# A change to a kernel

A Trainium2 kernel in raw Bass. Each change is traced through the code before it is run; then its result is given, and at the end why.

## The inputs

From the reference program:

~~~python
D_MODEL = 2048
BATCH = 1
SEQ = 256
DEPTH = 1
DEC_BATCH = 8
DEC_SEQ = 1
PAST_LEN = 256
PAGE_SIZE = 128
N_META = 16
SB_HEADS = 16
SB_HEAD_DIM = 64
D_ATTN = SB_HEADS * SB_HEAD_DIM
SB_SCALE = SB_HEAD_DIM ** -0.5
SB_BIAS_INIT = -7.0
Q_BLOCK = 128
D_CONV = D_MODEL // 2
CONV_WIDTH = 31
PEER_HEADS = 8
PEER_N_KEYS = 128
PEER_N_EXPERTS = PEER_N_KEYS * PEER_N_KEYS
PEER_QUERY_DIM = 256
PEER_HALF = PEER_QUERY_DIM // 2
PEER_TOPK = 16
PEER_TOKEN_CHUNK = 128
IN_COLS = 3 * D_ATTN + 2 * D_CONV + 2 * D_MODEL
SPLITS = (D_ATTN, 2 * D_ATTN, 3 * D_ATTN, 3 * D_ATTN + 2 * D_CONV, 3 * D_ATTN + 2 * D_CONV + D_MODEL)
RMS_EPS = 1e-6
LN_EPS = 1e-5
kernel_name = "hybrid_stickbreak_conformer_peer_step"
_drawn_inputs = setup_inputs
def setup_inputs(seed: int = 0) -> dict:
    key = jax.random.key(seed)
    ks = jax.random.split(key, 24)
    n_pages = PAST_LEN // PAGE_SIZE
    n_used = DEC_BATCH * n_pages
    n_pool = n_used + (n_used + 3) // 4
    f32 = jnp.float32
    def nrm(k, shape, scale):
        return jax.random.normal(k, shape, f32) * scale
    page_table = jax.random.permutation(ks[0], n_pool)[:n_used].reshape(DEC_BATCH, n_pages).astype(jnp.int32)
    return {
        'x_prompt': nrm(ks[1], (BATCH, SEQ, D_MODEL), 1.0),
        'x_sample': nrm(ks[2], (DEC_BATCH, DEC_SEQ, D_MODEL), 1.0),
        'cache_k': nrm(ks[3], (DEPTH, n_pool, PAGE_SIZE, SB_HEADS, SB_HEAD_DIM), 1.0),
        'cache_v': nrm(ks[4], (DEPTH, n_pool, PAGE_SIZE, SB_HEADS, SB_HEAD_DIM), 1.0),
        'state_conv': nrm(ks[5], (DEPTH, DEC_BATCH, CONV_WIDTH - 1, D_CONV), 0.5),
        'page_table': page_table,
        'meta_tokens': nrm(ks[6], (N_META, D_MODEL), 1.0),
        'norm_mix_g': 1.0 + nrm(ks[7], (DEPTH, D_MODEL), 0.02),
        'w_in': nrm(ks[8], (DEPTH, D_MODEL, IN_COLS), D_MODEL ** -0.5),
        'sb_bias': SB_BIAS_INIT + nrm(ks[22], (DEPTH, SB_HEADS), 0.1),
        'w_dw': nrm(ks[9], (DEPTH, CONV_WIDTH, D_CONV), CONV_WIDTH ** -0.5),
        'b_dw': nrm(ks[10], (DEPTH, D_CONV), 0.02),
        'conv_ln_g': 1.0 + nrm(ks[11], (DEPTH, D_CONV), 0.02),
        'conv_ln_b': nrm(ks[12], (DEPTH, D_CONV), 0.02),
        'w_branch_attn': nrm(ks[13], (DEPTH, D_ATTN, D_MODEL), D_ATTN ** -0.5),
        'w_branch_conv': nrm(ks[14], (DEPTH, D_CONV, D_MODEL), D_CONV ** -0.5),
        'w_out': nrm(ks[15], (DEPTH, D_MODEL, D_MODEL), D_MODEL ** -0.5),
        'norm_ffn_g': 1.0 + nrm(ks[16], (DEPTH, D_MODEL), 0.02),
        'w_query': nrm(ks[17], (DEPTH, D_MODEL, PEER_HEADS * PEER_QUERY_DIM), D_MODEL ** -0.5),
        'sub_keys': nrm(ks[18], (DEPTH, 2, PEER_N_KEYS, PEER_HALF), PEER_HALF ** -0.5),
        'expert_u': nrm(ks[19], (DEPTH, PEER_N_EXPERTS, D_MODEL), D_MODEL ** -0.5),
        'expert_v': nrm(ks[20], (DEPTH, PEER_N_EXPERTS, D_MODEL), 0.5 * PEER_HEADS ** -0.5),
        'norm_final_g': 1.0 + nrm(ks[21], (D_MODEL,), 0.02),
    }
def setup_inputs(seed=0):
    import zlib
    import numpy as np
    out = dict(_drawn_inputs(seed))
    spreads = {}
    factors = {'cache_k': 3.058,
     'cache_v': 2.873,
     'sb_bias': 8.0,
     'b_dw': 3.749,
     'conv_ln_g': 4.952,
     'conv_ln_b': 5.439,
     'w_branch_attn': 2.854,
     'norm_ffn_g': 4.301,
     'norm_final_g': 2.759}
    for name, (base, spread) in spreads.items():
        noise = np.random.default_rng([zlib.crc32(name.encode()), seed]).standard_normal(out[name].shape)
        drawn = base * np.exp(spread * noise) if base else spread * noise
        out[name] = __import__('jax').numpy.asarray(drawn.astype(out[name].dtype))
    for name, factor in factors.items():
        out[name] = (out[name] * factor).astype(out[name].dtype)
    return out
~~~

## The kernel

This version passes the check below. Parts that the changes do not touch are left out, as marked.

~~~python
from contextlib import ExitStack
import concourse.bass as bass
from concourse import mybir
F32 = mybir.dt.float32
F32R = mybir.dt.float32r
U32 = mybir.dt.uint32
I32 = mybir.dt.int32
ACT = mybir.ActivationFunctionType
ALU = mybir.AluOpType
AX_X = mybir.AxisListType.X
P = 128
D = 2048
KD = D // P
SEQ, DEC, META = 256, 8, 16
LIVE = SEQ + DEC
NT = LIVE + META
# ... lines 17 to 26 left out
HALF = 8
QT = HALF // 2
RAW, SPLIT = 4, 4
AHEAD = 3
# ... lines 31 to 35 left out
PAIR_QRY = PAIR_OUT + T_QRY // 2
PAIR_U = PAIR_QRY + NK // 2
HEAD_SPLITS = 28
# ... lines 39 to 43 left out
TT, RT = 3, 2
# ... lines 45 to 54 left out
def program(nc, ctx, weights, xT, gains, u_tiles, expert_v, v_rows, cache_k, cache_v, stateT, page_table, sb_bias,
# ... lines 56 to 65 left out
    raw = place("raw", 0, [P, RAW, HALF, P])
    hi = [place(f"hi{s}", at["raw"] + 2048 * s, [P, QT, P], F32R) for s in range(SPLIT)]
    lo = [place(f"lo{s}", at["hi3"] + 2048 * s, [P, QT, P], F32R) for s in range(SPLIT)]
# ... lines 69 to 71 left out
    gain = place("gain", at["iota"], [P, 3, KD])
# ... lines 73 to 96 left out
    X = 38400
    assert early <= X
    gates = place("gates", X, [P, 2 * KD, LIVE])
    h2 = [place("h2_hi", X, [P, KD, LIVE], F32R), place("h2_lo", X + 16896, [P, KD, LIVE], F32R)]
    Y = X + 33792
    x = place("x", Y, [P, KD, NT])
# ... lines 103 to 109 left out
    Z = at["tmp"]
    h = [place("h_hi", Z, [P, KD, NT], F32R), place("h_lo", Z + 17920, [P, KD, NT], F32R)]
# ... lines 112 to 117 left out
    sqs = place("sqs", Z + 17920, [P, KD, NT])
# ... lines 119 to 157 left out
    mx = [place("mx_hi", QK + 33792, [P, KD, LIVE], F32R), place("mx_lo", QK + 50688, [P, KD, LIVE], F32R)]
# ... lines 159 to 165 left out
    raw2 = [place("raw2_hi", QK, [P, KD, LIVE], F32R), place("raw2_lo", QK + 16896, [P, KD, LIVE], F32R)]
# ... lines 167 to 202 left out
    x2 = place("x2", X, [P, KD, LIVE])
# ... lines 204 to 212 left out
    ps = ctx.enter_context(nc.psum_tensor("ps", [P, 8, 512], F32))
# ... lines 214 to 219 left out
    x2_dram = nc.dram_tensor("x2_spill", [P, KD, LIVE], F32, kind="Internal").ap()
    def sem(name):
        return ctx.enter_context(nc.semaphore(name))
    raw_in = [[sem(f"raw_in{s}_{r}") for r in range(2)] for s in range(RAW)]
# ... lines 224 to 231 left out
    def vwait(dve):
        dve.wait_ge(vec_step, steps["vec"])
    a_halves = weights
    def load_half(sp, c, s, src):
        for r in range(2):
            sp.wait_ge(hi_done, 2 * c + r + 1)
            sp.wait_ge(lo_done, 2 * c + r + 1)
            sp.dma_start(raw[:, s, QT * r:QT * r + QT].rearrange("p a b -> p (a b)"),
                         src[:, QT * P * r:QT * P * (r + 1)]).then_inc(raw_in[s][r], 16)
    def raw_quarter(k):
        return raw[:, k // 2 % RAW, QT * (k % 2):QT * (k % 2) + QT]
    def split_hi(act, q0, k):
        act.wait_ge(raw_in[k // 2 % RAW][k % 2], 2 * q0 + 16 * (k // (2 * RAW)) + 16)
        act.wait_ge(mm_done, q0 + k + 1)
        nc.scalar.copy(hi[k % SPLIT][:], raw_quarter(k)).then_inc(hi_done, 1)
    def split_lo(dve, q0, k):
        dve.wait_ge(hi_done, q0 + k + 2 * RAW + 1)
        dve.wait_ge(mm_done, q0 + k + 1)
        nc.vector.tensor_tensor(lo[k % SPLIT][:], raw_quarter(k), hi[k % SPLIT][:].bitcast(F32),
# ... lines 251 to 259 stand in the diff
        pe.wait_ge(lo_done, q0 + k + 2 * RAW + 1)
        for j in range(QT):
            m = pe.matmul(out, lo[k % SPLIT][:, j], rhs[0][:, first + j, 0:n], start=False,
                          stop=stop and j == QT - 1)
        m.then_inc(mm_done, 1)
    def pe_tile(pe, i, b, rhs, n, bank=None):
        for r in range(4):
            quarter_products(pe, 8 * i, 4 * b + r, ps[:, b if bank is None else bank, 0:n], rhs, QT * r, n,
                             r == 0, r == 3)
    def pe_pairs(pe, first, last, rhs, n):
        with pe.Fori(first, last) as i:
            for b in range(2):
                pe.wait_ge(tile_free[b], i + 1)
                pe_tile(pe, i, b, rhs, n)
    def four(split, eng, i, b):
        for k in range(4 * b + AHEAD, 4 * b + AHEAD + 4):
            split(eng, 8 * i, k)
    def act_pairs(act, first, last, even, odd):
        with act.Fori(first, last) as i:
            for b, read in ((0, even), (1, odd)):
                four(split_hi, act, i, b)
                if read:
                    tile_done(act, i, b)
# ... lines 283 to 285 left out
    CALL = (None, 0, KC, KC + KD)
    CALL_N = KD
# ... lines 288 to 300 left out
    def dve_rstd(dve, n, rt, rs, tp, nth, dim, e, at_bank=7):
        dve.wait_ge(root_ready, nth)
        vchain(nc.vector.tensor_scalar(tp[:, 0:n], ps[:, at_bank, 0:n], 1.0 / dim, eps[:, e:e + 1], ALU.mult, ALU.add))
        vchain(nc.vector.scalar_tensor_tensor(out=rs[:, 0:n], in0=rt[:, 0:n], scalar=-0.5, in1=rt[:, 0:n],
                                              op0=ALU.mult, op1=ALU.mult))
        vwait(dve)
        vchain(nc.vector.tensor_tensor(rs[:, 0:n], rs[:, 0:n], tp[:, 0:n], ALU.mult))
        vwait(dve)
        vchain(nc.vector.scalar_tensor_tensor(out=rs[:, 0:n], in0=rs[:, 0:n], scalar=1.5, in1=rt[:, 0:n],
                                              op0=ALU.add, op1=ALU.mult))
        vwait(dve)
    def norm_scaled(src, slots, s, j, g, rs, n):
        nc.vector.scalar_tensor_tensor(out=slots[:, s, 0:n], in0=src[:, j, 0:n],
                                       scalar=gain[:, g, j:j + 1] if isinstance(j, int) else gain[:, g, bass.ds(j, 1)],
                                       in1=rs[:, 0:n], op0=ALU.mult, op1=ALU.mult).then_inc(norm_ready, 1)
# ... lines 316 to 322 left out
    def pe_tile_follow(pe, i, b, rhs, n, ready, count):
        for r in range(4):
            pe.wait_ge(ready, count + QT * (r + 1))
            quarter_products(pe, 8 * i, 4 * b + r, ps[:, b, 0:n], rhs, QT * r, n, r == 0, r == 3)
    zeros_made, w_zeroed = sem("zeros_made"), sem("w_zeroed")
    x_in = [sem(f"x_in{c}") for c in range(4)]
    gain_in, vec_in, const_ready = sem("gain_in"), sem("vec_in"), sem("const_ready")
    raw_h_hi, raw_h_lo = sem("raw_h_hi"), sem("raw_h_lo")
    fill0, glu_done = sem("fill0"), sem("glu_done")
    x_sq_dve = sem("x_sq_dve")
# ... lines 333 to 380 left out
    tap_at.update({t: TAPS_DONE + n for n, t in enumerate(rest)})
    TAPS_LEFT = len(rest)
    TAPS_IN = 3 * [7, 6, 6, 4, 4, 4, 6, 7] + [8, 8, 7, 5, 4, 4, 6, 2]
    STATE_AT = [1, 4, 6, 9, 12, 14, 17, 20]
    assert sum(TAPS_IN) >= TAPS_LEFT and len(STATE_AT) == KC
    ZCOLS = [slice(0, (ZW + ZM) // 2), slice((ZW + ZM) // 2, ZW + ZM)]
    def slot(i):
        return 2 * (i % 2) + i // 2
    def main_of(t, i):
        return t[:, 256 * slot(i):256 * slot(i) + 256]
    def last_of(t, i):
        return t[:, 1024 + P * slot(i):1024 + P * slot(i) + P]
    def main_bank(i):
        return ps[:, 2 + i % 2, 256 * (i // 2):256 * (i // 2) + 256]
    def last_bank(i):
        return ps[:, 4 + 2 * (i % 2), P * (i // 2):P * (i // 2) + P]
    def taps_of(t):
        ends = [min(TAPS_LEFT, sum(TAPS_IN[:n])) for n in (t, t + 1)]
        return range(*ends)
    with nc.Block() as block:
# ... lines 401 to 415 stand in the diff
            def stream(first, last):
                with sp.Fori(first, last) as i:
                    for s in range(RAW):
                        load_half(sp, 4 * i + s, s, a_halves[4 * i + s])
            stream(1, PAIR_V + 2)
            for b in range(2):
                sp.wait_ge(tile_free[b], PAIR_V + 1)
            sp.dma_start(kvT.rearrange("(j p) t -> p j t", p=P), qkv[:, KA:3 * KA, :]).then_inc(kv_done, 16)
            stream(PAIR_V + 2, PAIR_GLU + 2)
            sp.wait_ge(conv_done, 3 * KC)
            sp.dma_start(conv_p.rearrange("(j p) t -> p j t", p=P), cv[:, :, META + SEQ:]).then_inc(kv_done, 16)
            stream(PAIR_GLU + 2, PAIR_IN - 1)
            sp.wait_ge(st_new, 1)
            sp.dma_start(conv_s.rearrange("p j b t -> p (j b t)"), st[:, 1:KC * DEC * PADC + 1]).then_inc(kv_done, 16)
            stream(PAIR_IN - 1, PAIR_IN + 1)
            sp.wait_ge(kv_done, 16 * 3)
        @block.gpsimd
        def _(pool):
            pool.sem_inc(tile_free[0], 1)
# ... lines 435 to 499 left out
            pool.wait_ge(tile_free[1], PAIR_V + 1)
            for n in range(4):
                pool.wait_ge(page_in[n], 16 * 5)
            for r in range(2):
                for odd in range(2):
                    c = 2 * META * odd + META * r
                    pool.wait_ge(bd_ready, 4 + 2 * r + odd)
                    nc.gpsimd.tensor_copy(
                        kvbd[HD * r:HD * r + HD].rearrange("p (j o) c -> p j o c", o=2)[:, :, odd, c:c + META],
                        qkv[HD * r:HD * r + HD, KA:3 * KA].rearrange("p (j o) t -> p j o t", o=2)[:, :, odd, LIVE:NT])\
                        .then_inc(bd_ready, 1)
            pool.wait_ge(bd_ready, 8)
            for n in range(NP + 4, 2 * NP):
                pool.wait_ge(page_used, n // 4 * 4)
                page(n)
            pool.wait_ge(st_free, 1)
            nc.gpsimd.tensor_copy(st[:, PADC:PADC + KC * DEC * PADC].rearrange("p (q t) -> p q t", t=PADC)[:, :, 0],
                                  stn[:].rearrange("p j b -> p (j b)")).then_inc(st_new, 1)
        @block.scalar
        def _(act):
            act.sem_inc(hi_done, 2 * RAW)
            act.wait_ge(fill0, 3)
            nc.scalar.activation(root[:, 0:2], eps[:], ACT.Copy, scale=1.0)
            act.wait_ge(gain_in, 16)
# ... lines 524 to 535 stand in the diff
                return f
            def glu_gate(i):
                act.wait_ge(glu_done, i - PAIR_V + 1)
                nc.scalar.activation(sg[:], ps[:, 0, 0:NT], ACT.Sigmoid).then_inc(tile_free[0], 1)
            def gate_out(i, b):
                nc.scalar.copy(gates[:, 2 * (i - PAIR_GLU) + b, :], ps[:, b, 0:LIVE]).then_inc(tile_free[b], 1)
            def hi_one(t, r):
                split_hi(act, 8 * (PAIR_GLU + t // 2), 4 * (t % 2) + AHEAD + r)
            def zero_cells(m):
                act.wait_ge(zeros_made, 1)
                act.dma_start(w_dram[ZERO_N * m:ZERO_N * m + ZERO_N].rearrange("n p t -> p n t"),
                              spread(zeros[:], 1, ZERO_N)).then_inc(w_zeroed, 16)
            def out(t):
                tile_done(act, PAIR_GLU + t // 2, t % 2)
                gate_out(PAIR_GLU + t // 2, t % 2)
                if t % 2:
                    zero_cells(t // 2)
            def gate_tile(t):
                for r in range(4):
                    hi_one(t, r)
                out(t)
            def keep_z(g):
                act.wait_ge(z_ready, 2 * (g + 1))
                for i in (0, 2, 1, 3):
                    nc.scalar.activation(main_of(z, i), main_bank(i), ACT.Identity,
                                         bias=bias[:, GH * g + i:GH * g + i + 1]).then_inc(z_kept, 1)
                act.wait_ge(last_ready, 2 * (g + 1))
                for i in (0, 2, 1, 3):
                    nc.scalar.activation(last_of(z, i), last_bank(i), ACT.Identity,
                                         bias=bias[:, GH * g + i:GH * g + i + 1]).then_inc(z_kept, 1)
            def abs_z(g):
                act.wait_ge(z_masked, 3 * (g + 1))
                nc.scalar.activation(e[:], z[:], ACT.Abs).then_inc(abs_done, 1)
            def exp_z(g):
                act.wait_ge(abs_done, g + 1)
                nc.scalar.activation(e[:], e[:], ACT.Exp, scale=-1.0).then_inc(e_done, 1)
            def ln_z(g):
                act.wait_ge(e_done, g + 1)
                nc.scalar.activation(e[:], e[:], ACT.Ln, bias=1.0).then_inc(ln_done, 1)
# ... lines 575 to 588 stand in the diff
                    if j is not None:
                        norm_hi_part(act, h, work, j % 4, j, j, NT)
            act_pairs(act, PAIR_Q, PAIR_V, copy_out(0), copy_out(1))
            for i in range(PAIR_V, PAIR_GLU):
                for r in range(4):
                    split_hi(act, 8 * i, AHEAD + r)
                    if i == PAIR_SOFT and r == 3:
                        act.wait_ge(d_vec, 1)
                        nc.scalar.activation(ed[:], zd[:], ACT.Abs).then_inc(d_act, 1)
                tile_done(act, i, 0)
                glu_gate(i)
                for r in range(4):
                    split_hi(act, 8 * i, 4 + AHEAD + r)
                    if i == PAIR_SOFT and r == 0:
                        act.wait_ge(d_act, 1)
                        nc.scalar.activation(ed[:], ed[:], ACT.Exp, scale=-1.0).then_inc(d_act, 1)
                    if i == PAIR_SOFT and r == 2:
                        act.wait_ge(d_act, 2)
                        nc.scalar.activation(ed[:], ed[:], ACT.Ln, bias=1.0).then_inc(d_act, 1)
                    if i == PAIR_PAGES and r == 0:
# ... lines 609 to 653 left out
                if g == NG - 1:
                    act.wait_ge(z_ready, 2 * NG)
                    act.wait_ge(last_ready, 2 * NG)
                    act.wait_ge(zm_ready, NG)
                    act.wait_ge(o_done, 3)
                    act.wait_ge(d_vec, 3)
                    nc.scalar.copy(at_p[0][:, 0:KA // 2], attn[:, 0:KA // 2]).then_inc(at_hi, 1)
                gate_tile(t + 6)
                for r in range(4):
                    hi_one(t + 7, r)
                if g == NG - 1:
                    act.wait_ge(o_done, NG + 1)
                    nc.scalar.copy(at_p[0][:, KA // 2:KA], attn[:, KA // 2:KA]).then_inc(at_hi, 1)
                out(t + 7)
        @block.tensor
        def _(pe):
            pe.sem_inc(o_done, 1)
            pe.sem_inc(mm_done, SPLIT)
            pe.wait_ge(fill0, 3)
# ... lines 673 to 680 stand in the diff
                    pe.wait_ge(x_sum, 3)
                    for j in range(QT):
                        m = pe.matmul(ps[:, 7, 0:NT], ones[:], sqs[:, j, :], start=j == 0, stop=j == QT - 1)
                    m.then_inc(sum_ready, 1)
            pe_tile(pe, 1, 1, h2, LIVE, 3)
            pe_pairs(pe, 2, PAIR_Q, h2, LIVE)
            pe.wait_ge(tile_free[0], PAIR_Q + 1)
            pe_tile_follow(pe, PAIR_Q, 0, h, NT, norm_lo, 0)
            pe.wait_ge(tile_free[1], PAIR_Q + 1)
            pe.wait_ge(const_ready, 10 + KC)
            for j in range(KA):
                m = pe.transpose(ps[0:DEC, 2 + j // 4, P * (j % 4):P * (j % 4) + P], qkv[:, j, SEQ:LIVE], ident[:])
            m.then_inc(q_tr, 1)
            pe_tile(pe, PAIR_Q, 1, h, NT)
            pe_pairs(pe, PAIR_Q + 1, PAIR_V, h, NT)
            def gate_tile(t):
                pe.wait_ge(tile_free[t % 2], PAIR_GLU + t // 2 + 1)
                pe_tile(pe, PAIR_GLU + t // 2, t % 2, h, LIVE)
            def head(g, i):
# ... lines 700 to 729 left out
            def suffix_sums(g):
                parts = sp_hi, sp_lo
                pe.wait_ge(sp_parts, 3 * (g + 1))
                for b in range(2):
                    o = ps[:, 2 + b, :]
                    last = o.rearrange("p (i c) -> p i c", i=2)[:, :, P:256]
                    for n in range(2):
                        pe.matmul(o, neg_tri_r[:], parts[n][:, 512 * b:512 * b + 512], start=n == 0, stop=False)
                    for n in range(2):
                        pe.matmul(last, neg_ones_r[:],
# ... lines 740 to 791 left out
            for i in range(PAIR_V, PAIR_GLU):
                for b in range(2):
                    pe.wait_ge(tile_free[b], i + 1)
                    pe_tile(pe, i, b, h, NT)
# ... lines 796 to 798 left out
                    pe.wait_ge(d_act, 5)
                if PAIR_PAGES <= i < PAIR_PAGES + 4:
                    page_outputs(i - PAIR_PAGES)
            pe.wait_ge(pick_done, 2)
            pick_heads()
            pe.wait_ge(bd_ready, 8)
            values(0)
            scores(0)
            for t in range(GATE_TILES):
                gate_tile(t)
                if t in T_AFTER:
                    suffix_sums(T_AFTER.index(t))
                if t in O_AFTER:
                    if t == O_AFTER[0]:
                        pe.wait_ge(d_vec, 3)
                    outputs(O_AFTER.index(t))
                if t in Z_AFTER:
                    values(Z_AFTER.index(t))
                    scores(Z_AFTER.index(t))
        @block.vector
        def _(dve):
            dve.sem_inc(lo_done, 2 * RAW)
# ... lines 821 to 836 stand in the diff
                    .then_inc(tile_free[t % 2], 1)
            def add_squares(into, more, squares, sums):
                dve.wait_ge(x_sq, squares)
                if sums:
# ... lines 841 to 859 stand in the diff
                        q_out(0)
                        q_out(1)
                        q_out(2)
                    j = norm_at(step)
                    if j is not None:
                        if j >= 4:
                            dve.wait_ge(norm_lo, j - 3)
                            dve.wait_ge(norm_hi, j - 3)
                        norm_scaled(x, work, j % 4, j, 0, rstd, NT)
                    j = norm_at(step - 2)
                    if j is not None:
                        norm_lo_part(dve, h, work, j % 4, j, j, NT)
                if t > 2:
                    q_out(t)
            dve.wait_ge(vec_in, 16 * 5)
            dve.wait_ge(part_ready, 1)
            vchain(nc.vector.tensor_copy(page_f[:], pages[:]))
            vwait(dve)
            nc.vector.tensor_scalar(rows[:], page_f[:], float(P), part[:, 0:1], ALU.mult,
                                    ALU.add).then_inc(rows_ready, 1)
            four(split_lo, dve, PAIR_Q, 0)
            dve.wait_ge(q_tr, 1)
            nc.vector.tensor_copy(q8[:], ps[0:DEC, 2:4, :].rearrange("p a b -> p (a b)")).then_inc(q8_done, 1)
            four(split_lo, dve, PAIR_Q, 1)
# ... lines 884 to 889 left out
            def page_products(b, g):
# ... lines 891 to 894 left out
                nc.vector.tensor_tensor(prod[:], ring[:, 2 * (b % 2) + g, :], qb[b % 2][:], ALU.mult)\
# ... lines 896 to 900 left out
            def page_heads():
                dve.wait_ge(page_used, 2 * NP)
                nc.vector.tensor_tensor(vm[:].rearrange("p (h d) -> p h d", h=HEADS),
                                        ps[:, 2:4, :].rearrange("p a (h d) -> p (a h) d", d=HD),
                                        spread(mk16[:], 2, HD), ALU.mult).then_inc(vm_ready, 1)
            def glu_out(c):
                i = PAIR_V + c
                tile_done(dve, i, 1)
                dve.wait_ge(tile_free[0], i + 2)
                nc.vector.tensor_tensor(cv[:, c, PADC + META:], ps[:, 1, 0:SEQ], sg[:, 0:SEQ], ALU.mult)\
                    .then_inc(conv_done, 1)
                nc.vector.tensor_tensor(cv[:, c, PADC:PADC + META], ps[:, 1, LIVE:NT], sg[:, LIVE:NT], ALU.mult)\
                    .then_inc(conv_done, 1)
                nc.vector.tensor_tensor(stn[:, c, :], ps[:, 1, SEQ:LIVE], sg[:, SEQ:LIVE], ALU.mult)\
# ... lines 915 to 918 left out
            def first_tap(c):
                nc.vector.tensor_scalar(yc[:, c, 0:SEQ], cv[:, c, META:META + SEQ], dw[:, c, 0:1],
                                        cvec[:, 0, c:c + 1], ALU.mult, ALU.add).then_inc(tap_done, 1)
            def tap(j, k):
                return nc.vector.scalar_tensor_tensor(out=yc[:, j, 0:SEQ], in0=cv[:, j, k + META:k + META + SEQ],
                                                      scalar=dw[:, j, k:k + 1], in1=yc[:, j, 0:SEQ],
                                                      op0=ALU.mult, op1=ALU.add)
# ... lines 926 to 934 left out
            for i in range(PAIR_K, PAIR_GLU):
                b = i - PAIR_K
                for k in range(8):
                    split_lo(dve, 8 * i, AHEAD + k)
                    if b < DEC and k % 4 == 3:
                        page_products(b, k // 4)
                    last = 2 * b + k // 4 - 1
                    if 0 <= last < NP and k % 4 == 1:
                        page_sums(last // PAGES, last % PAGES)
# ... lines 944 to 953 left out
                    if i == PAIR_SOFT + 1 and k == 4:
# ... lines 955 to 959 left out
                        vchain(nc.vector.tensor_tensor(bm4[:], bias[0:GH * META].rearrange("p (g i) -> p g i", i=GH),
                                                       spread(m16[:], 1, NG), ALU.mult))
# ... lines 962 to 974 left out
            def lo_one(t, r):
                split_lo(dve, 8 * (PAIR_GLU + t // 2), 4 * (t % 2) + AHEAD + r)
# ... lines 977 to 982 left out
            def state_conv(js):
                for j in js:
                    old = st[:, DEC * PADC * j:DEC * PADC * (j + 1)].rearrange("p (b t) -> p b t", t=PADC)
                    vchain(nc.vector.tensor_tensor(stp[:], old, spread(dw[:, j, 0:PADC], 1, DEC), ALU.mult))
# ... lines 987 to 989 left out
            def state_newest():
                dve.sem_inc(st_free, 1)
                for j in range(KC):
                    vchain(nc.vector.scalar_tensor_tensor(out=yc[:, j, SEQ:LIVE], in0=stn[:, j, :],
                                                          scalar=dw[:, j, PADC:TAPS], in1=yc[:, j, SEQ:LIVE],
                                                          op0=ALU.mult, op1=ALU.add))
# ... lines 996 to 1105 left out
    def mid_sync(sp):
        sp.dma_start(x[:], xT).then_inc(x_back, 16)
        def stream(first, last):
            with sp.Fori(first, last) as i:
                for s in range(RAW):
                    load_half(sp, 4 * i + s, s, a_halves[4 * i + s])
# ... lines 1112 to 1115 left out
        sp.wait_ge(x2_done, KD)
        sp.dma_start(x2_dram, x[:, :, 0:LIVE]).then_inc(spill_done, 16)
        stream(PAIR_OUT + 1, PAIR_QRY)
        for s in range(RAW):
            load_half(sp, 4 * PAIR_QRY + s, s, u_tiles[s])
        sp.wait_ge(spill_done, 16)
    def mid_gpsimd(pool):
# ... lines 1123 to 1133 left out
        with pool.Fori(0, KD // 2) as i:
# ... lines 1135 to 1139 left out
    def mid_scalar(act):
# ... lines 1141 to 1144 left out
        for m in range(32):
            split_hi(act, 8 * (PAIR_IN + m // 8), m % 8 + AHEAD)
# ... lines 1147 to 1167 left out
        with act.Fori(PAIR_CV, PAIR_BR) as i:
            for b in range(2):
                four(split_hi, act, i, b)
# ... lines 1171 to 1173 left out
        with act.Fori(PAIR_BR, PAIR_OUT) as i:
            for b in range(2):
                four(split_hi, act, i, b)
# ... lines 1177 to 1185 left out
        four(split_hi, act, PAIR_OUT, 0)
        split_hi(act, 8 * PAIR_OUT, 4 + AHEAD)
        act_root(act, root2, 3, D, 0, LIVE)
        for k in range(1, 4):
            split_hi(act, 8 * PAIR_OUT, 4 + AHEAD + k)
            if k < 3:
                norm_hi_part(act, h2, work2, k - 1, k - 1, CALL_N + k - 1, LIVE)
        with act.Fori(PAIR_OUT + 1, PAIR_QRY) as i:
            for b in range(2):
                j = 2 * (i - PAIR_OUT) + b
                for k in range(4):
                    split_hi(act, 8 * i, 4 * b + AHEAD + k)
                    if k == 0:
                        norm_hi_part(act, h2, work2, b, j, CALL_N + j, LIVE)
    def mid_tensor(pe):
        def branch_tile(i, b, rhs):
            for r in range(4):
                quarter_products(pe, 8 * i, 4 * b + r, ps[:, 2 * b + r // 2, 0:LIVE], rhs,
                                 QT * (r % 2), LIVE, r % 2 == 0, r % 2 == 1)
# ... lines 1205 to 1222 left out
        pe_tile_follow(pe, PAIR_BR, 0, mx, LIVE, mx_lo, 0)
        pe.wait_ge(tile_free[1], PAIR_BR + 1)
        pe_tile(pe, PAIR_BR, 1, mx, LIVE)
# ... lines 1226 to 1235 left out
        pe_tile_follow(pe, PAIR_OUT, 0, raw2, LIVE, raw2_lo, 0)
        pe_sum(pe, acc2, CALL[2], KD, LIVE)
        def query_tile(i, b, at=3):
            pe.wait_ge(tile_free[b], i + 1)
            for r in range(4):
                if r == at:
                    scores(i if b else i - 1, 1 - b)
                quarter_products(pe, 8 * i, 4 * b + r, ps[:, b, 0:LIVE], raw2, QT * r, LIVE, r == 0, r == 3)
# ... lines 1244 to 1248 left out
        pe.wait_ge(norm_lo, CALL_N + KD)
        pe.wait_ge(tile_free[0], PAIR_QRY + 1)
        for r in range(4):
            if r == 2:
                scores(PAIR_QRY - 1, 1)
            quarter_products(pe, 8 * PAIR_QRY, r, ps[:, 0, 0:LIVE], h2, QT * r, LIVE, r == 0, r == 3)
# ... lines 1255 to 1259 left out
    def mid_vector(dve):
        for m in range(32):
            n = m // 4
            split_lo(dve, 8 * (PAIR_IN + m // 8), m % 8 + AHEAD)
            if m == 4:
                dve.wait_ge(mu_ready, 1)
            if 4 <= m < 8:
                for j in (2 * (m - 4), 2 * (m - 4) + 1):
                    nc.vector.scalar_tensor_tensor(out=yc[:, j, :], in0=ps[:, 6, 0:LIVE], scalar=-1.0 / DC,
                                                   in1=yc[:, j, :], op0=ALU.mult, op1=ALU.add)\
# ... lines 1270 to 1272 left out
            if 14 <= m < 18:
                for j in (2 * (m - 14), 2 * (m - 14) + 1):
                    nc.vector.tensor_tensor(yc[:, j, :], yc[:, j, :], rstd2[:], ALU.mult).then_inc(nrm_done, 1)
# ... lines 1276 to 1280 left out
            if m % 4 == 3:
                b = n % 2
                tile_done(dve, PAIR_IN + n // 2, b)
                dve.wait_ge(sig_done, 2 * n // SIG + 1)
                nc.vector.tensor_tensor(gates[:, 2 * n:2 * n + 2, :], gates[:, 2 * n:2 * n + 2, :],
                                        ps[:, 2 * b:2 * b + 2, 0:LIVE], ALU.mult).then_inc(tile_free[b], 1)
        dve.wait_ge(sig_done, 2 * KD // SIG)
        dve.wait_ge(tile_free[0], PAIR_CV + 1)
        dve.wait_ge(tile_free[1], PAIR_CV + 1)
        with dve.Fori(PAIR_CV, PAIR_BR) as i:
            for b in range(2):
                four(split_lo, dve, i, b)
                n = 2 * (i - PAIR_CV) + b
                tile_done(dve, i, b)
                nc.vector.tensor_tensor(t2[:], gates[:, bass.ds(2 * n + KD, 2), :], ps[:, 2 * b:2 * b + 2, 0:LIVE],
                                        ALU.mult).then_inc(t1_done, 1)
# ... lines 1297 to 1305 left out
        with dve.Fori(PAIR_BR, PAIR_OUT) as i:
            for b in range(2):
                four(split_lo, dve, i, b)
                t = 2 * (i - PAIR_BR) + b
                tile_done(dve, i, b)
# ... lines 1311 to 1316 left out
                nc.vector.scalar_tensor_tensor(out=raw2[1][:, t, :], in0=x[:, t, 0:LIVE],
                                               scalar=gain[:, 1, bass.ds(t, 1)],
                                               in1=raw2[0][:, t, :].bitcast(F32), op0=ALU.mult,
                                               op1=ALU.subtract).then_inc(raw2_lo, 1)
        dve.sem_inc(sc_done, 2)
        def query_out(i, b):
            tile_done(dve, i, b)
            head = i - PAIR_OUT if isinstance(i, int) else bass.ds(i - PAIR_OUT, 1)
            nc.vector.tensor_tensor(qdec[:, b, head, :], ps[:, b, SEQ:LIVE],
                                    rstd2[:, SEQ:LIVE] if isinstance(i, int) else rstd2[:, SEQ:LIVE].unsqueeze(1),
                                    ALU.mult).then_inc(dec_query, 1)
            nc.vector.tensor_tensor(qry[:, b, 0:SEQ], ps[:, b, 0:SEQ], rstd2[:, 0:SEQ], ALU.mult)\
# ... lines 1329 to 1334 left out
        four(split_lo, dve, PAIR_OUT, 0)
        split_lo(dve, 8 * PAIR_OUT, 4 + AHEAD)
        dve_rstd(dve, LIVE, root2, rstd2, tmp2, 3, D, 0)
        query_out(PAIR_OUT, 0)
        for k in range(1, 4):
            split_lo(dve, 8 * PAIR_OUT, 4 + AHEAD + k)
            if k > 1:
                norm_lo_part(dve, h2, work2, k - 2, k - 2, CALL_N + k - 2, LIVE)
# ... lines 1343 to 1346 left out
        with dve.Fori(PAIR_OUT + 1, PAIR_QRY) as i:
            for b in range(2):
# ... lines 1349 to 1353 left out
                for k in range(4):
                    split_lo(dve, 8 * i, 4 * b + AHEAD + k)
                    if k == 1:
                        norm_lo_part(dve, h2, work2, b, j, CALL_N + j, LIVE)
                keep_scores(j - 1, 1 - b)
                query_out(i, b)
        split_lo(dve, 8 * PAIR_QRY, AHEAD)
# ... lines 1361 to 1374 left out
    PAIR_H = PAIR_QRY + DEC_PAIRS
# ... lines 1376 to 1410 left out
    def halves(eng, w_part, split, between, after_pass):
        def half(p, i, k, last=2):
            c = NK * p + 8 * i + k
            for r in range(last):
                split(eng, C0 * 2 + 2 * (c - k), 2 * k + AHEAD + r)
            if k % 2 == 0 and last == 2:
                w_part(c + 2, p, i, k + 2)
            between(p, i, k)
        for p in range(2):
            if p == 0:
# ... lines 1421 to 1423 left out
                for first, last in ((FIRST, SECOND), (SECOND, LATE)):
                    between(0, None, None)
                    with eng.Fori(first, last) as i:
# ... lines 1427 to 1444 left out
    def experts_sync(sp):
# ... lines 1446 to 1450 left out
        def u_tiles_in(first, last):
            with sp.Fori(first, last) as i:
                for s in range(RAW):
# ... lines 1454 to 1458 left out
        for s in range(RAW):
# ... lines 1460 to 1479 left out
        with sp.Fori(PAIR_W, PAIR_U - 1) as i:
            for s in range(RAW):
# ... lines 1482 to 1489 left out
        for s in range(RAW):
# ... lines 1491 to 1497 left out
        for s in range(RAW):
# ... lines 1499 to 1505 left out
        def stream(first, last):
            with sp.Fori(first, last) as i:
                for s in range(RAW):
                    load_half(sp, C0 + 4 * i + s, s, expert_v[0, 4 * i + s])
        load_half(sp, C0 + RAW, 0, expert_v[0, RAW])
        spill(PAIR_U - 1, 1)
        for s in range(1, RAW):
            load_half(sp, C0 + RAW + s, s, expert_v[0, RAW + s])
# ... lines 1514 to 1517 left out
        sp.dma_start(x2[:, KD - 1], x2_dram[:, KD - 1]).then_inc(x2_in, 16)
        for first, last in ((1, CHUNKS - UP_CHUNKS - 1), (CHUNKS - UP_CHUNKS - 1, NK // 8 - 1)):
            with sp.Fori(first, last) as i:
                for h in range(2):
                    for s in range(RAW):
                        load_half(sp, C0 + 8 * i + 4 * h + 4 + s, s, expert_v[0, 8 * i + 4 * h + 4 + s])
                        if first == 1 and h == 1 and s == 0:
# ... lines 1525 to 1528 left out
        with sp.Fori(0, NK // 4) as i:
            for s in range(RAW):
# ... lines 1531 to 1582 left out
    def experts_scalar(act):
# ... lines 1584 to 1598 left out
        def up_pair(i, after):
            for k in range(8):
                split_hi(act, 8 * i, AHEAD + k)
                after(k)
                if k % 4 == 3:
                    tile_done(act, i, k // 4)
                    gelu(i, k // 4)
        def up_pairs(first, last):
            act_pairs(act, first, last, lambda i: gelu(i, 0), lambda i: gelu(i, 1))
# ... lines 1608 to 1634 left out
        halves(act, w_part, split_hi, between, after_pass)
# ... lines 1636 to 1642 left out
        for j in range(HALF, KD):
            scaled(j)
    def experts_vector(dve):
# ... lines 1646 to 1650 left out
        def lo_next(q0, n=1):
            for _ in range(n):
                split_lo(dve, q0, AHEAD + seen["split"])
                seen["split"] += 1
                if (q0, seen["split"]) in hooks:
                    hooks[q0, seen["split"]]()
        def top16(rows, tiles, scores, out, q0, base):
# ... lines 1658 to 1660 left out
            def best8(dst, idx, src):
                lo_next(q0)
                step(nc.vector.max(dst, src))
                lo_next(q0)
# ... lines 1665 to 1675 left out
            lo_next(q0)
# ... lines 1677 to 1682 left out
            for t in range(tiles):
                part_, v, ix = cand[rows, t].rearrange("p a b -> p (a b)"), top2[rows, t], pos2[rows, t]
                lo_next(q0)
# ... lines 1686 to 1690 left out
                lo_next(q0)
# ... lines 1692 to 1694 left out
            lo_next(q0)
# ... lines 1696 to 1704 left out
            for q in range(2):
                lo_next(q0)
# ... lines 1707 to 1709 left out
                lo_next(q0)
                after()
                step(nc.vector.tensor_tensor(m, m, spread(idx1f[rows, ts, q, :], 2, PK), ALU.mult))
                lo_next(q0)
# ... lines 1714 to 1724 left out
        def soft_second(b):
# ... lines 1726 to 1731 left out
            nc.vector.tensor_tensor(w, w, spread(back, 3, PK), ALU.mult).then_inc(soft, 1)
        def cells_of(b):
            heads = slice(BATCH * b, BATCH * b + BATCH)
            first, second = (chosen[:, q, 0:RT, heads] for q in range(2))
# ... lines 1736 to 1739 left out
            nc.vector.tensor_scalar(wsum[:], second, float(P), None, ALU.mult).then_inc(cell_step, 1)
            dve.wait_ge(cell_step, 2 * b + 1)
            nc.vector.tensor_tensor(wsum[:], wsum[:], first, ALU.add).then_inc(cell_step, 1)
            dve.wait_ge(cell_step, 2 * b + 2)
            for t in range(RT):
                nc.vector.tensor_scalar(widx[:, t, heads], wsum[:, t], float(TD),
                                        part[:, 0:1] if t == 0 else poff[:, 2:3], ALU.mult,
# ... lines 1747 to 1752 left out
        q0 = 8 * PAIR_QRY
        seen["split"] = 1
        lo_next(q0, 2)
# ... lines 1756 to 1760 left out
        top16(slice(0, DROWS), 1, shd, lambda q: chosen[0:DROWS, q, 2:3, 0:1, :], q0, 0)
        assert seen["split"] <= 8 * DEC_PAIRS
        lo_next(q0, 8 * DEC_PAIRS - seen["split"])
        DEC_STEPS = seen["steps"]
        seen["steps"] = 0
        for hd in range(PH):
            if hd % 2 == 0:
                q0 = 8 * PAIR_H + HEAD_SPLITS * hd
# ... lines 1769 to 1775 left out
            top16(slice(0, P), RT, sh, lambda q: chosen[:, q, 0:RT, hd:hd + 1, :], q0, base)
            lo_next(q0, HEAD_SPLITS * (hd % 2 + 1) - seen["split"])
        def sel_from_choices():
            nc.vector.tensor_scalar(poff[:, 0:1], part[:, 0:1], float(TG - DEC - P), None, ALU.add).then_inc(sel_made, 1)
            nc.vector.tensor_tensor(mod8.rearrange("p (h t) -> p h t", t=DEC),
                                    ident[:].rearrange("p (h t) -> p h t", t=DEC),
                                    spread(iota[:, 0:DEC], 1, P // DEC), ALU.mult).then_inc(sel_seen, 1)
# ... lines 1783 to 1787 left out
            first, second = (chosen[:, q, 1:3].rearrange("p t h k -> p t (h k)") for q in range(2))
            nc.vector.scalar_tensor_tensor(out=gsel[:, 1], in0=first, scalar=float(NK), in1=second,
                                           op0=ALU.mult, op1=ALU.add).then_inc(sel_made, 1)
            nc.vector.scalar_tensor_tensor(out=gsel[:, 0], in0=second, scalar=float(P), in1=first,
                                           op0=ALU.mult, op1=ALU.add).then_inc(sel_seen, 1)
            dve.wait_ge(sel_seen, 3)
            dve.wait_ge(sel_made, 2)
            for t in range(2):
                nc.vector.tensor_scalar(gsel[:, 0, t], gsel[:, 0, t], float(TG), poff[:, t:t + 1],
                                        ALU.mult, ALU.add).then_inc(sel_made, 1)
# ... lines 1798 to 1800 left out
        def idx_from_sel():
            dve.wait_ge(sel_in, 16 * sum(P // n for n in GROUPS))
            nc.vector.tensor_copy(gidx[:, 0], gch[:, 0]).then_inc(idx_made, 1)
            for p in range(2):
                nc.vector.tensor_scalar(gidx[:, 1 + p], gch[:, 1], 2.0, float(p), ALU.mult,
                                        ALU.add).then_inc(idx_made, 1)
        def times_up(m, h, nth):
            dve.wait_ge(w_in[h], 16 * nth + 16)
            wv = W[:, bass.ds(4 * m, 4), :]
            nc.vector.tensor_tensor(wv, wv, wld[:, h], ALU.mult).then_inc(w_mul, 1)
# ... lines 1811 to 1816 left out
        def add_rows(g, n, j, b, nth):
            dve.wait_ge(gat_in[b], 16 * nth + 16)
            dve.wait_ge(gat_used, n + 1)
            nc.vector.scalar_tensor_tensor(out=gacc[:, g], in0=gat[b][:], scalar=gw[:, bass.ds(j, 1)],
                                           in1=gacc[:, g], op0=ALU.mult, op1=ALU.add).then_inc(gat_used, 1)
        def weigh_rows(g):
            rows_of = slice(G_FIRST[g], G_FIRST[g] + GROUPS[g])
            dve.wait_ge(gu_in[g], 16 * GROUPS[g])
            nc.vector.tensor_tensor(gw[:, rows_of], gu[:, rows_of], gch[:, 2, rows_of], ALU.mult).then_inc(gw_made, 1)
            dve.wait_ge(gw_made, g + 1)
        weighed_groups = [0]
        def between(p, i, k):
            if i is None:
# ... lines 1830 to 1863 left out
        def after_pass(p):
            if p == 0:
                dve.wait_ge(x2_in, 16 * KD)
# ... lines 1867 to 1885 left out
        for k in range(8):
            split_lo(dve, 8 * PAIR_R, AHEAD + k)
# ... lines 1888 to 1895 left out
        def lo_pairs(first, last):
            with dve.Fori(first, last) as i:
                for k in range(8):
                    split_lo(dve, 8 * i, AHEAD + k)
# ... lines 1900 to 1908 left out
        with dve.Fori(PAIR_W, PAIR_U - 1) as i:
            for k in range(8):
                split_lo(dve, 8 * i, AHEAD + k)
                if k in (1, 3, 5):
                    weighed(i, k // 2)
        for k in range(8):
            split_lo(dve, 8 * (PAIR_U - 1), AHEAD + k)
# ... lines 1916 to 1918 left out
        halves(dve, w_part, split_lo, between, after_pass)
        dve_rstd(dve, LIVE, fin_r[:, 0], fin_r[:, 1], fin_r[:, 2], 4, D, 0, bank(0))
        for q in range(4):
            dve.wait_ge(fin_gain, HALF if q < 2 else KD if q == 3 else KD - 4)
            nc.vector.tensor_tensor(x2[:, 4 * q:4 * q + 4, :], x2[:, 4 * q:4 * q + 4, :],
                                    spread(fin_r[:, 1], 1, 4), ALU.mult).then_inc(y_done, 1)
    def experts_tensor(pe):
        pe.wait_ge(tile_free[1], PAIR_QRY + 1)
        pe_tile(pe, PAIR_QRY, 1, h2, LIVE)
        pe_pairs(pe, PAIR_QRY + 1, PAIR_U, h2, LIVE)
        def f(c, k, r, start, stop, again=False):
            pe.wait_ge(wlo_done, c + 1)
            pe.wait_ge(hi_done, 2 * C0 + 2 * c + r + 2 * RAW + 1)
            a, b = hi[(2 * k + r) % SPLIT], lo[(2 * k + r) % SPLIT]
            for j in range(QT):
                if again and j % 2 == 0:
                    pe.wait_ge(acc_hi, (QT * r + j) // 2 + 1)
# ... lines 1936 to 1938 left out
                pe.matmul(ps[:, bank(QT * r + j), 0:2 * TD], a[:, j], whl[k // 2 % 2][:, k % 2].rearrange("p a n -> p (a n)"),
                          start=start, stop=False, skip_group_check=True)
            pe.wait_ge(lo_done, 2 * C0 + 2 * c + r + 2 * RAW + 1)
            for j in range(QT):
                m = pe.matmul(ps[:, bank(QT * r + j), 0:TD], b[:, j], whl[k // 2 % 2][:, k % 2, 0], start=False, stop=stop,
# ... lines 1944 to 1993 left out
def build(nc, arrays):
# ... lines 1995 to 1999 left out
    outs = {"yT": (P, KD, LIVE), "kvT": (2 * DA, NT), "conv_p": (DC, TAPS - 1), "conv_s": (P, KC, DEC, TAPS - 1)}
# ... lines 2001 to 2006 left out
def kernel(**inputs):
# ... lines 2008 to 2027 left out
    arrays = {
        "weights": weights.reshape(-1, P, HALF * P),
        "xT": columns(tokens).transpose(0, 2, 1),
# ... lines 2031 to 2053 left out
~~~

## The check

Each version is built for the chip and then run in the instruction-level simulator with its race detector on. The run must end, and the outputs must be finite and agree with the reference within bounds. A version can fail by a data race, a semaphore race, a deadlock, NaN or inf, wrong values, a read of memory that it has not written, or a refusal by the build. The simulator fills memory that was never written with NaN and refuses most reads of bytes that still belong to an earlier tile.

## Change 1, to the kernel above

~~~diff
--- before.py
+++ after.py
@@ -251,9 +251,11 @@
                                 ALU.subtract).then_inc(lo_done, 1)
     def tile_done(eng, i, b):
         eng.wait_ge(mm_done, 8 * i + 4 * b + 4 + SPLIT)
-    def quarter_products(pe, q0, k, out, rhs, first, n, start, stop):
+    def quarter_products(pe, q0, k, out, rhs, first, n, start, stop, ready=None):
         pe.wait_ge(hi_done, q0 + k + 2 * RAW + 1)
         for j in range(QT):
+            if ready is not None:
+                pe.wait_ge(ready, first + j + 1)
             a = hi[k % SPLIT][:, j]
             pe.matmul(out, a, rhs[0][:, first + j, 0:n], start=start and j == 0, stop=False)
             pe.matmul(out, a, rhs[1][:, first + j, 0:n], start=False, stop=False)
@@ -401,15 +403,21 @@
         @block.sync
         def _(sp):
             def first_quarter(n):
-                s, r = n // 2, n % 2
-                sp.dma_start(raw[:, s, QT * r:QT * r + QT].rearrange("p a b -> p (a b)"),
-                             a_halves[s][:, QT * P * r:QT * P * (r + 1)]).then_inc(raw_in[s][r], 16)
+                s, b = n // 2, n % 2
+                h, r = 2 * b + s // 2, s % 2
+                sp.dma_start(raw[:, s, QT * b:QT * b + QT].rearrange("p a b -> p (a b)"),
+                             a_halves[h][:, QT * P * r:QT * P * (r + 1)]).then_inc(raw_in[s][b], 16)
+            def x_part(c, first, last):
+                sp.dma_start(x[:, first:last], xT[:, first:last]).then_inc(x_in[c], 16)
             sp.dma_start(gain[:], gains).then_inc(gain_in, 16)
-            for c in range(4):
-                sp.dma_start(x[:, QT * c:QT * c + QT], xT[:, QT * c:QT * c + QT]).then_inc(x_in[c], 16)
-                first_quarter(c)
-            for n in range(4, 2 * RAW):
-                first_quarter(n)
+            x_part(0, 0, 2)
+            first_quarter(0)
+            x_part(0, 2, QT)
+            first_quarter(1)
+            for c in range(1, 4):
+                x_part(c, QT * c, QT * c + QT)
+                first_quarter(2 * c)
+                first_quarter(2 * c + 1)
             for t, src in ((dw, w_dwT), (cvec, conv_vecs), (bias, sb_bias), (pages, page_table)):
                 sp.dma_start(t[:], src).then_inc(vec_in, 16)
             sp.dma_start(st[:, 0:KC * DEC * PADC], stateT.rearrange("p j b t -> p (j b t)")).then_inc(vec_in, 16)
@@ -524,12 +532,14 @@
             def x_square(j):
                 nc.scalar.square(sqs[:, j, :], x[:, j, :]).then_inc(x_sq, 1)
             for c in range(4):
-                act.wait_ge(x_in[c], 16)
                 for j in range(QT * c, QT * c + QT):
+                    act.wait_ge(x_in[c], 32 if c == 0 and j >= 2 else 16)
                     nc.scalar.activation(h2[0][:, j, :], x[:, j, 0:LIVE], ACT.Copy, scale=gain[:, 0, j:j + 1])\
                         .then_inc(raw_h_hi, 1)
-                if c < AHEAD:
-                    split_hi(act, 0, c)
+                    if j % QT == 1:
+                        split_hi(act, 0, 2 * c)
+                if c < 3:
+                    split_hi(act, 0, 2 * c + 1)
             def copy_out(b):
                 def f(i):
                     nc.scalar.copy(qkv[:, 2 * i + b, :], ps[:, b, 0:NT]).then_inc(tile_free[b], 1)
@@ -575,14 +585,12 @@
             def exp_t(g):
                 act.wait_ge(t_added, 2 * (g + 1))
                 nc.scalar.activation(e[:], z[:], ACT.Exp).then_inc(a_ready, 1)
-            for k in range(4):
-                split_hi(act, 0, AHEAD + k)
-                for j in range(3 * k, 3 * k + 3):
-                    x_square(j)
             for t in range(1, 2 * PAIR_Q):
                 for k in range(4):
                     step = 4 * (t - 2) + k - LATER
                     split_hi(act, 8 * (t // 2), 4 * (t % 2) + AHEAD + k)
+                    for j in range(3 * k, 3 * k + 3 if t == 1 else 0):
+                        x_square(j)
                     if step == 0:
                         act_root(act, root, 1, D, 0, NT)
                     j = norm_at(step - 1)
@@ -673,8 +681,10 @@
             for _ in range(5):
                 pe.matmul(ps[:, 6, :].rearrange("p (a b) -> p a b", a=4), ones[:], spread(ones[:], 1, 4),
                           start=True, stop=True)
-            pe_tile_follow(pe, 0, 0, h2, LIVE, raw_h_lo, 0)
-            pe_tile(pe, 0, 1, h2, LIVE)
+            for r in range(4):
+                for b in range(2):
+                    quarter_products(pe, 0, 2 * r + b, ps[:, b, 0:LIVE], h2, QT * r, LIVE, r == 0, r == 3,
+                                     None if b else raw_h_lo)
             for r in range(4):
                 quarter_products(pe, 8, r, ps[:, 2, 0:LIVE], h2, QT * r, LIVE, r == 0, r == 3)
                 if r == LATER - 1:
@@ -821,16 +831,18 @@
             dve.sem_inc(glu_done, 1)
             dve.wait_ge(gain_in, 16)
             for c in range(4):
-                dve.wait_ge(x_in[c], 16)
                 for j in range(QT * c, QT * c + QT):
+                    dve.wait_ge(x_in[c], 32 if c == 0 and j >= 2 else 16)
                     dve.wait_ge(raw_h_hi, j + 1)
                     nc.vector.scalar_tensor_tensor(out=h2[1][:, j, :], in0=x[:, j, 0:LIVE], scalar=gain[:, 0, j:j + 1],
                                                    in1=h2[0][:, j, :].bitcast(F32), op0=ALU.mult,
                                                    op1=ALU.subtract).then_inc(raw_h_lo, 1)
-                if c < AHEAD:
-                    split_lo(dve, 0, c)
+                    if j % QT == 1:
+                        split_lo(dve, 0, 2 * c)
+                if c < 3:
+                    split_lo(dve, 0, 2 * c + 1)
             def q_out(t):
-                tile_done(dve, t // 2, t % 2)
+                tile_done(dve, t // 2, t % 2 if t > 1 else 1)
                 bank = t if t < 4 else t % 2
                 nc.vector.scalar_tensor_tensor(out=qkv[:, t, 0:LIVE], in0=ps[:, bank, 0:LIVE], scalar=HD ** -0.5,
                                                in1=rstd[:, 0:LIVE], op0=ALU.mult, op1=ALU.mult)\
@@ -841,19 +853,19 @@
                     dve.wait_ge(x_sum, sums)
                 nc.vector.tensor_tensor(sqs[:, into:into + QT, :], sqs[:, into:into + QT, :],
                                         sqs[:, more:more + QT, :], ALU.add).then_inc(x_sum, 1)
-            for k in range(4):
-                split_lo(dve, 0, AHEAD + k)
-                j = KD - 4 + k
-                nc.vector.tensor_tensor(sqs[:, j, :], x[:, j, :], x[:, j, :], ALU.mult).then_inc(x_sq_dve, 1)
-            add_squares(0, QT, 2 * QT, 0)
             for t in range(1, 2 * PAIR_Q):
                 for k in range(4):
                     step = 4 * (t - 2) + k - LATER
                     split_lo(dve, 8 * (t // 2), 4 * (t % 2) + AHEAD + k)
-                    if t == 1 and k == 1:
+                    if t == 1:
+                        j = KD - 4 + k
+                        nc.vector.tensor_tensor(sqs[:, j, :], x[:, j, :], x[:, j, :], ALU.mult).then_inc(x_sq_dve, 1)
+                    if t == 2 and k == 0:
+                        add_squares(0, QT, 2 * QT, 0)
+                    if t == 2 and k == 1:
                         dve.wait_ge(x_sq_dve, 4)
                         add_squares(2 * QT, 3 * QT, 3 * QT, 0)
-                    if t == 1 and k == 2:
+                    if t == 2 and k == 2:
                         add_squares(0, 2 * QT, 3 * QT, 2)
                     if step == 0:
                         dve_rstd(dve, NT, root, rstd, tmp, 1, D, 0)
~~~

### Trace

1. The hunks, in order.
   - `quarter_products` gains `ready`: one wait per stationary block `j`.
   - Sync preamble: `first_quarter(n)` loads a different source quarter into slot `raw[:, s, QT*b..]`. `x` group 0 arrives by two DMAs, both on `x_in[0]`.
   - ACT preamble: `x_in` waits per `j` (16 or 32); seven `split_hi` calls interleaved with the raw `h2[0]` writes.
   - ACT loop: `x_square` moves from t = 0 to t = 1.
   - PE: tiles 0 and 1 interleave by quarter into banks 0 and 1.
   - DVE preamble: the same waits and split order; `q_out(0)` waits for tile 1.
   - DVE loop: own squares move to t = 1, `add_squares` to t = 2.

2. Does the new weight order match the products? PE uses k = 2r + b for tile b, quarter r. `raw_quarter(k)` is slot k//2 = r, half k%2 = b. The load with n = k has s = r, b = k%2, `h = 2*b + s//2`, source quarter s%2. For k = 0: h 0, quarter 0. For k = 3 (r 1, b 1): h 2, quarter 1. For k = 7 (r 3, b 1): h 3, quarter 1. Tile 1 occupies halves 2 and 3, so all agree. Loads run n = 0, 1, then 2..7 for c = 1..3, all eight once, each on its own `raw_in[s][b]`, one increment before `stream(1, ...)`. That stream waits `hi_done` and `lo_done` at 2c+r+1, which is 9 for c = 4, r = 0: eight from `sem_inc` plus split 0. The right reader is covered.

3. Do seven splits stay in sequence? c = 0 issues k 0 at j = 1, then k 1; c = 1 issues 2 (j = 5), 3; c = 2 issues 4 (j = 9), 5; c = 3 issues 6 (j = 13) and nothing after. The loop begins at t = 1 with `4 + AHEAD + 0` = 7. The count is contiguous on ACT and on DVE.

4. Can the interleaving lock? `split_hi` k = 4 at j = 9 waits `mm_done` 5: SPLIT 4 plus quarter 0. Quarter 0 needs `raw_h_lo` 1..4, hi 0 and lo 0, all of which precede on ACT and DVE. k = 5 after j = 11 needs quarter 1 (b 1, same activations). k = 6 at j = 13 needs quarter 2, which wants `raw_h_lo` up to 8, and DVE passes 8 in c = 1. t = 1, k 0 (k = 7) needs quarter 3. t = 1, k 3 (k = 10) needs `mm_done` 11, seven quarters, with activations all made by then. The preamble has no cycle.

5. Is an operand of `h2` read early? For b = 0 every j waits `raw_h_lo >= QT*r + j + 1`; `raw_h_lo` j+1 follows `raw_h_hi` j+1 through the DVE wait. For b = 1 there is no wait, but quarter 2r precedes it on the same PE stream and waited for all four. Banks 0 and 1 are separate, so one group's `start` does not clear the other's bits: per the Trainium skill's PSUM page the clearing covers only the bank written. That suspicion is answered.

6. `q_out(0)`: tile 0 ends with quarter 6, tile 1 with quarter 7. `tile_done(dve, 0, 1)` waits `mm_done` 12, all eight. The substitution covers both tiles.

7. Squares. ACT makes j 0..11 in t = 1; the DVE makes 12..15 in t = 1. `add_squares(0, QT, 2*QT, 0)` at t = 2, k 0 waits `x_sq` 8; the second waits `x_sq_dve` 4 in front and `x_sq` 12; the third waits `x_sum` 2. PE waits `x_sum` 3 after quarter r = LATER-1 of tile 2. The third sum follows the split k = 13, which waits `mm_done` 14, ten quarters, so r = 1 must have run. For LATER of 2 or more this is met; for LATER = 1 it would lock. LATER's value is in lines left out, so nothing is settled from it.

8. Activations in. The sync queue issues `x_part(0, 0, 2)` with `.then_inc(x_in[0], 16)`, then `first_quarter(0)`, then `x_part(0, 2, QT)` with `.then_inc(x_in[0], 16)`. No wait stands between the first and the third. ACT for j = 0 runs `act.wait_ge(x_in[c], 32 if c == 0 and j >= 2 else 16)`, so 16. Is 16 necessarily the first DMA? The two copies are in flight at once, each adding 16 in parts as its engines finish. The Trainium skill's DMA page says that completion is not in issue order and that, with two in-flight DMAs sharing a semaphore, a wait for the first one's count can be filled by increments of the second, while part of the first has not landed. Here `x_in[0]` = 16 can be, for example, 12 from blocks 0..1 and 4 from blocks 2..3. Then ACT reads `x[:, 0, 0:LIVE]` with partitions not yet written.

9. Does something else order the two? `first_quarter(0)` between them is a DMA on `raw_in[0][0]`, with no wait. `gain_in` 16 comes from an earlier DMA and says nothing about `x`. The DVE makes the same wait at 16 for j = 0, 1; its `raw_h_hi` wait follows ACT, which itself relied on that count. The wait for 32 at j ≥ 2 is the full total and sound, as are `x_in[1..3]` at 16 with one DMA each. Before the change, `x_in[0]` had one increment of 16. So a wait at an intermediate value of a semaphore with two unordered incrementers is new here, and it remains open.

10. Weighing. Weight order, split sequence, banks and squares hold, with LATER the one unread number. The first compute wait that touches `x` is the wait at 16 on `x_in[0]`, which different increments can meet on every schedule; a race detector should report it at the start as a semaphore race. The unordered read of `x` is its consequence, and a deadlock through LATER is only possible and comes later. The forecast is a semaphore race on `x_in[0]`.

Verdict before the run: it fails with a semaphore race (chance of passing: 13 in 100).

### Result

The version failed with a semaphore race.

~~~text
SemaphoreRace: Activation (I-778) waits for semaphore $124 x_in0 >= 16, which can be met by SP (I-166) (incremented it to 16) and also by SP (I-168) (incremented it to 32): on hardware the wait may pass after either.
~~~

## Trying a fix

Step 8 found this fault: Activation (I-778) waits for `x_in0 >= 16`, which SP's I-168, the second `x_part(0, ...)`, can help meet besides I-166. The repair gives that second part its own semaphore, and cures the DVE's copy of the wait, named in step 9.

~~~diff
--- before.py
+++ after.py
@@ -328,5 +328,5 @@
             quarter_products(pe, 8 * i, 4 * b + r, ps[:, b, 0:n], rhs, QT * r, n, r == 0, r == 3)
     zeros_made, w_zeroed = sem("zeros_made"), sem("w_zeroed")
-    x_in = [sem(f"x_in{c}") for c in range(4)]
+    x_in = [sem(f"x_in{c}") for c in range(5)]
     gain_in, vec_in, const_ready = sem("gain_in"), sem("vec_in"), sem("const_ready")
     raw_h_hi, raw_h_lo = sem("raw_h_hi"), sem("raw_h_lo")
@@ -413,5 +413,5 @@
             x_part(0, 0, 2)
             first_quarter(0)
-            x_part(0, 2, QT)
+            x_part(4, 2, QT)
             first_quarter(1)
             for c in range(1, 4):
@@ -534,5 +534,5 @@
             for c in range(4):
                 for j in range(QT * c, QT * c + QT):
-                    act.wait_ge(x_in[c], 32 if c == 0 and j >= 2 else 16)
+                    act.wait_ge(x_in[4 if c == 0 and j >= 2 else c], 16)
                     nc.scalar.activation(h2[0][:, j, :], x[:, j, 0:LIVE], ACT.Copy, scale=gain[:, 0, j:j + 1])\
                         .then_inc(raw_h_hi, 1)
@@ -833,5 +833,5 @@
             for c in range(4):
                 for j in range(QT * c, QT * c + QT):
-                    dve.wait_ge(x_in[c], 32 if c == 0 and j >= 2 else 16)
+                    dve.wait_ge(x_in[4 if c == 0 and j >= 2 else c], 16)
                     dve.wait_ge(raw_h_hi, j + 1)
                     nc.vector.scalar_tensor_tensor(out=h2[1][:, j, :], in0=x[:, j, 0:LIVE], scalar=gain[:, 0, j:j + 1],
~~~

Each of the five loads of `x` now raises a semaphore of its own to 16, and both engines wait for that full count before they read its blocks, so no other increment can meet a wait. The early start on blocks 0 and 1 stays. The new risks are one more semaphore against the 256 on the core, of which some are reserved, and a lock of the moved sums if `LATER`, which is not printed, is 1. Both look unlikely. Chance of passing: 84 in 100.

The patched version passed the check.

The run confirms that the check passes with five `x_in` semaphores, and that no lock followed from `LATER`, whose value is left out; the patched version was not run on a chip. The patch cures the fault: `x_in[4]` carries blocks 2 and 3 alone, on ACT and DVE alike. It gives up one semaphore and no overlap. Its hunks were not tested singly, and no further printed place needs mending.

## Why change 1 failed

The rule is in the message and in the DMA page of the Trainium skill: two in-flight DMAs on one semaphore can fill an intermediate count between them before the first has landed. Before the change, one DMA filled each of `x_in[0]` to `x_in[3]`, and both engines waited for its full 16. A chip could read stale partitions of `x[:, 0]`, so it could be harmed too, though no chip run shows it.

The trace in hindsight. Step 8 decided it, with step 9 excluding any other ordering between the two DMAs. Step 7 rested on `LATER`, whose value is left out. The patched version leaves those square and sum lines as they are and passes, so the possible lock at `LATER` = 1 does not occur in it.

To carry over. When several DMA increments share a semaphore, as when one DMA is split in two, check each wait for less than the full total: every increment that it does not count must be ordered after the wait or after the increments that it counts, since the first 16 need not be the first DMA.
